# Rework of the HGRN2 score products, their masks and the deferred schedule of the even layer

A Trainium2 kernel in Tile, reviewed for correctness before it was run.

## The reference

~~~python
import jax, jax.numpy as jnp
from jax import lax
import numpy as np
D_MODEL = 2048
BATCH = 1
SEQ = 256
DEPTH = 2
N_EVEN = (DEPTH + 1) // 2
N_ODD = DEPTH // 2
BRANCH = D_MODEL
MIX_WIDTH = 2 * BRANCH
A_HEAD_DIM = 128
A_HEADS = BRANCH // A_HEAD_DIM
A_CHUNK = 32
B_GROUPS = 8
B_GROUP_DIM = BRANCH // B_GROUPS
C_CONV = 3
D_HEAD_DIM = 64
D_HEADS = BRANCH // D_HEAD_DIM
D_GROUPS = 4
D_HPG = D_HEADS // D_GROUPS
D_STATE = 128
D_CONV = 3
D_CHUNK = 64
D_XBC = BRANCH + 2 * D_GROUPS * D_STATE
EPS = 1e-6
EV_SIZES = (BRANCH, BRANCH, BRANCH, BRANCH, BRANCH, BRANCH, BRANCH)
OD_SIZES = (BRANCH, BRANCH, BRANCH, BRANCH, BRANCH, D_XBC, 2 * D_HEADS)
EV_COLS = sum(EV_SIZES)
OD_COLS = sum(OD_SIZES)
kernel_name = "hybrid_hgrn2_fnet_shortconv_ssd_encoder"
def rms_norm(x, w):
    xf = x.astype(jnp.float32)
    y = xf * lax.rsqrt(jnp.mean(xf * xf, axis=-1, keepdims=True) + EPS) * w.astype(jnp.float32)
    return y.astype(x.dtype)
def split_cols(t, sizes):
    idx = np.cumsum(np.array(sizes))[:-1].tolist()
    return jnp.split(t, idx, axis=-1)
def flip(t):
    return t[:, ::-1]
def centred_dwconv(u, w):
    k_w = w.shape[0]
    pad = k_w // 2
    length = u.shape[1]
    up = jnp.pad(u, ((0, 0), (pad, pad), (0, 0)))
    y = up[:, 0:length] * w[0]
    for k in range(1, k_w):
        y = y + up[:, k:k + length] * w[k]
    return y
def gla_chunked(q, k, v, logf):
    bn, length, h, dk = q.shape
    dv = v.shape[-1]
    nc = length // A_CHUNK
    chunks = lambda t: jnp.moveaxis(t.reshape(bn, nc, A_CHUNK, h, t.shape[-1]), 1, 0)
    mask = jnp.tril(jnp.ones((A_CHUNK, A_CHUNK), dtype=bool))
    def step(state, inp):
        qc, kc, vc, gc = inp
        b = jnp.cumsum(gc, axis=1)
        b_last = b[:, -1:]
        q_in = qc * jnp.exp(b)
        k_in = kc * jnp.exp(-b)
        scores = jnp.where(mask, jnp.einsum('bihk,bjhk->bhij', q_in, k_in), 0.0)
        o = (jnp.einsum('bhij,bjhv->bihv', scores, vc)
             + jnp.einsum('bihk,bhkv->bihv', q_in, state))
        k_end = kc * jnp.exp(b_last - b)
        state = (jnp.exp(b_last[:, 0])[..., None] * state
                 + jnp.einsum('bjhk,bjhv->bhkv', k_end, vc))
        return state, o
    s0 = jnp.zeros((bn, h, dk, dv), q.dtype)
    _, o = lax.scan(step, s0, (chunks(q), chunks(k), chunks(v), chunks(logf)))
    return jnp.moveaxis(o, 0, 1).reshape(bn, length, h, dv)
def hgrn2_mixer(a_q, a_i, a_ff, a_fb, lb, norm_w):
    bn, length, _ = a_q.shape
    heads = lambda t: t.astype(jnp.float32).reshape(bn, length, A_HEADS, A_HEAD_DIM)
    q, v = heads(a_q), heads(a_i)
    lb = lb.astype(jnp.float32).reshape(A_HEADS, A_HEAD_DIM)
    def gates(zf):
        z = heads(zf)
        logf = jnp.log(lb + (1.0 - lb) * jax.nn.sigmoid(z))
        key = (1.0 - lb) * jax.nn.sigmoid(-z)
        return key, logf
    k_f, g_f = gates(a_ff)
    k_b, g_b = gates(a_fb)
    o = (gla_chunked(q, k_f, v, g_f)
         + flip(gla_chunked(flip(q), flip(k_b), flip(v), flip(g_b))))
    o = o * lax.rsqrt(jnp.mean(o * o, axis=-1, keepdims=True) + EPS)
    return (o.reshape(bn, length, BRANCH) * norm_w.astype(jnp.float32)).astype(a_q.dtype)
def fourier_mixer(u, fw, fb):
    bn, length, _ = u.shape
    ug = u.astype(jnp.float32).reshape(bn, length, B_GROUPS, B_GROUP_DIM)
    mixed = jnp.fft.fft2(ug, axes=(1, 3), norm="ortho").real
    y = jnp.einsum('blgc,gcd->blgd', mixed, fw.astype(jnp.float32)).reshape(bn, length, BRANCH)
    return (y + fb.astype(jnp.float32)).astype(u.dtype)
def ssd_chunked(x, dt, a, bm, cm):
    bn, length, g, hg, p = x.shape
    n = bm.shape[-1]
    nc = length // D_CHUNK
    chunks = lambda t: jnp.moveaxis(t.reshape(bn, nc, D_CHUNK, *t.shape[2:]), 1, 0)
    mask = jnp.tril(jnp.ones((D_CHUNK, D_CHUNK), dtype=bool))[None, :, :, None, None]
    def step(state, inp):
        xc, dtc, bc, cc = inp
        acum = jnp.cumsum(dtc * a, axis=1)
        decay = jnp.exp(jnp.where(mask, acum[:, :, None] - acum[:, None, :], -jnp.inf))
        xdt = xc * dtc[..., None]
        cb = jnp.einsum('bign,bjgn->bijg', cc, bc)
        y = jnp.einsum('bijg,bijgh,bjghp->bighp', cb, decay, xdt)
        y = y + jnp.einsum('bign,bghpn->bighp', cc, state) * jnp.exp(acum)[..., None]
        to_end = jnp.exp(acum[:, -1:] - acum)
        state = (state * jnp.exp(acum[:, -1])[..., None, None]
                 + jnp.einsum('bjgn,bjgh,bjghp->bghpn', bc, to_end, xdt))
        return state, y
    s0 = jnp.zeros((bn, g, hg, p, n), x.dtype)
    _, y = lax.scan(step, s0, (chunks(x), chunks(dt), chunks(bm), chunks(cm)))
    return jnp.moveaxis(y, 0, 1).reshape(bn, length, g, hg, p)
def ssd_mixer(d_xbc, d_dt, d_z, conv_w, conv_b, dt_bias, a_log, d_skip, norm_w):
    bn, length, _ = d_xbc.shape
    xbc = jax.nn.silu(centred_dwconv(d_xbc, conv_w) + conv_b).astype(jnp.float32)
    xs, bm, cm = split_cols(xbc, (BRANCH, D_GROUPS * D_STATE, D_GROUPS * D_STATE))
    xs = xs.reshape(bn, length, D_GROUPS, D_HPG, D_HEAD_DIM)
    bm = bm.reshape(bn, length, D_GROUPS, D_STATE)
    cm = cm.reshape(bn, length, D_GROUPS, D_STATE)
    dt = jax.nn.softplus(d_dt.astype(jnp.float32).reshape(bn, length, 2, D_HEADS)
                         + dt_bias.astype(jnp.float32))
    dt = dt.reshape(bn, length, 2, D_GROUPS, D_HPG)
    a = (-jnp.exp(a_log.astype(jnp.float32))).reshape(2, D_GROUPS, D_HPG)
    y = (ssd_chunked(xs, dt[:, :, 0], a[0], bm, cm)
         + flip(ssd_chunked(flip(xs), flip(dt[:, :, 1]), a[1], flip(bm), flip(cm))))
    y = y + xs * d_skip.astype(jnp.float32).reshape(D_GROUPS, D_HPG)[..., None]
    y = y.reshape(bn, length, BRANCH) * jax.nn.silu(d_z.astype(jnp.float32))
    return rms_norm(y, norm_w).astype(d_z.dtype)
def even_layer(h, w_in, w_out, lb, hgrn_nw, fw, fb):
    a_q, a_i, a_ff, a_fb, a_g, b_u, b_g = split_cols(h @ w_in, EV_SIZES)
    a_out = hgrn2_mixer(a_q, a_i, a_ff, a_fb, lb, hgrn_nw) * jax.nn.silu(a_g)
    b_out = fourier_mixer(b_u, fw, fb) * jax.nn.silu(b_g)
    return jnp.concatenate([a_out, b_out], axis=-1) @ w_out
def odd_layer(h, w_in, w_out, sconv_w, conv_w, conv_b, dt_bias, a_log, d_skip, ssd_nw):
    c_in, c_b, c_c, c_g, d_z, d_xbc, d_dt = split_cols(h @ w_in, OD_SIZES)
    c_out = c_b * centred_dwconv(c_c * c_in, sconv_w) * jax.nn.silu(c_g)
    d_out = ssd_mixer(d_xbc, d_dt, d_z, conv_w, conv_b, dt_bias, a_log, d_skip, ssd_nw)
    return jnp.concatenate([c_out, d_out], axis=-1) @ w_out
def setup_inputs(seed: int = 0) -> dict:
    key = jax.random.key(seed)
    ks = jax.random.split(key, 18)
    f32 = jnp.float32
    nrm = lambda k, shape, s: jax.random.normal(k, shape, f32) * s
    dt_init = jnp.exp(jax.random.uniform(ks[14], (N_ODD, 2, D_HEADS), f32)
                      * (np.log(0.1) - np.log(0.001)) + np.log(0.001))
    return {
        "x": nrm(ks[0], (BATCH, SEQ, D_MODEL), 1.0),
        "norm_w": 1.0 + nrm(ks[1], (DEPTH, D_MODEL), 0.02),
        "final_norm_w": 1.0 + nrm(ks[2], (D_MODEL,), 0.02),
        "ev_w_in": nrm(ks[3], (N_EVEN, D_MODEL, EV_COLS), D_MODEL ** -0.5),
        "ev_w_out": nrm(ks[4], (N_EVEN, MIX_WIDTH, D_MODEL), MIX_WIDTH ** -0.5),
        "hgrn_lb_logits": nrm(ks[5], (DEPTH + 1, BRANCH), 0.1),
        "hgrn_norm_w": 1.0 + nrm(ks[6], (N_EVEN, BRANCH), 0.02),
        "fnet_w": nrm(ks[7], (N_EVEN, B_GROUPS, B_GROUP_DIM, B_GROUP_DIM), B_GROUP_DIM ** -0.5),
        "fnet_b": nrm(ks[8], (N_EVEN, BRANCH), 0.01),
        "od_w_in": nrm(ks[9], (N_ODD, D_MODEL, OD_COLS), D_MODEL ** -0.5),
        "od_w_out": nrm(ks[10], (N_ODD, MIX_WIDTH, D_MODEL), MIX_WIDTH ** -0.5),
        "sconv_w": nrm(ks[11], (N_ODD, C_CONV, BRANCH), C_CONV ** -0.5),
        "ssd_conv_w": nrm(ks[12], (N_ODD, D_CONV, D_XBC), D_CONV ** -0.5),
        "ssd_conv_b": nrm(ks[13], (N_ODD, D_XBC), 0.01),
        "ssd_dt_bias": dt_init + jnp.log(-jnp.expm1(-dt_init)),
        "ssd_a_log": jnp.log(jax.random.uniform(ks[15], (N_ODD, 2, D_HEADS), f32, 1.0, 16.0)),
        "ssd_d": 1.0 + nrm(ks[16], (N_ODD, D_HEADS), 0.1),
        "ssd_norm_w": 1.0 + nrm(ks[17], (N_ODD, BRANCH), 0.02),
    }
def reference(x, norm_w, final_norm_w, ev_w_in, ev_w_out, hgrn_lb_logits, hgrn_norm_w,
              fnet_w, fnet_b, od_w_in, od_w_out, sconv_w, ssd_conv_w, ssd_conv_b,
              ssd_dt_bias, ssd_a_log, ssd_d, ssd_norm_w):
    lower_bounds = jnp.cumsum(jax.nn.softmax(hgrn_lb_logits.astype(jnp.float32), axis=0), axis=0)
    for layer in range(DEPTH):
        h = rms_norm(x, norm_w[layer])
        if layer % 2 == 0:
            e = layer // 2
            x = x + even_layer(h, ev_w_in[e], ev_w_out[e], lower_bounds[layer],
                               hgrn_norm_w[e], fnet_w[e], fnet_b[e])
        else:
            o = layer // 2
            x = x + odd_layer(h, od_w_in[o], od_w_out[o], sconv_w[o], ssd_conv_w[o],
                              ssd_conv_b[o], ssd_dt_bias[o], ssd_a_log[o], ssd_d[o],
                              ssd_norm_w[o])
    return rms_norm(x, final_norm_w)
_drawn_inputs = setup_inputs
def setup_inputs(seed=0):
    import zlib
    import numpy as np
    out = dict(_drawn_inputs(seed))
    spreads = {}
    factors = {'final_norm_w': 7.647,
     'hgrn_norm_w': 5.823,
     'fnet_b': 25.534,
     'ssd_conv_b': 7.334,
     'ssd_norm_w': 19.548}
    for name, (base, spread) in spreads.items():
        noise = np.random.default_rng([zlib.crc32(name.encode()), seed]).standard_normal(out[name].shape)
        drawn = base * np.exp(spread * noise) if base else spread * noise
        out[name] = __import__('jax').numpy.asarray(drawn.astype(out[name].dtype))
    for name, factor in factors.items():
        out[name] = (out[name] * factor).astype(out[name].dtype)
    return out
~~~

## The kernel before

This version passed the check below.

~~~python
from contextlib import ExitStack
import numpy as np
import concourse.bass as bass
from concourse import mybir
from concourse._compat import with_exitstack
F32 = mybir.dt.float32
F32R = mybir.dt.float32r
U32 = mybir.dt.uint32
AF = mybir.ActivationFunctionType
ALU = mybir.AluOpType
ADD, SUB, MUL, MIN, MAX = ALU.add, ALU.subtract, ALU.mult, ALU.min, ALU.max
P = 128
D = 2048
L = 256
KT = D // P
EPS = 1e-6
NC, NS = P + 1, P - 1
BIG = 2.0 ** 62
TINY = 2.0 ** -62
PCOL = {}
_n = 0
for _k, _w in (("nw0", 16), ("nw1", 16), ("fnw", 16), ("lb0", 16), ("lb1", 16), ("lb2", 16),
               ("hnw", 16), ("fb", 16), ("sc0", 16), ("sc1", 16), ("sc2", 16), ("cw0", 24),
               ("cw1", 24), ("cw2", 24), ("cb", 24), ("dsk", 16), ("snw", 16), ("f0", 16), ("f128", 16),
               ("dtb", 1), ("alog", 1)):
    PCOL[_k] = _n
    _n += _w
NPAR = -(-_n // 32) * 32
CCOL = {}
_n = 0
for _k, _w in (("ident", 128), ("o2048", 128)):
    CCOL[_k] = _n
    _n += _w
NCON = _n
ACOL = {}
_n = 0
for _k, _w in (("rf", 256), ("rb", 256), ("mf", 128), ("mb", 128), ("ml", 128),
               ("tc", 256), ("cl", 2 * NC), ("sl", 2 * NS)):
    ACOL[_k] = _n
    _n += _w
NACON = _n
def sub(t, off, dims):
    return bass.AP(t.tensor, t.offset + off, [t.ap[0]] + [tuple(d) for d in dims])
@with_exitstack
def encoder_kernel(ctx: ExitStack, tc, xT, xN, w_ev, w_evo, w_od, w_odo, fw, fnr, par, con, acon, tric, outN):
    nc = tc.nc
    V, S, PE = nc.vector, nc.scalar, nc.tensor
    cpool = ctx.enter_context(tc.tile_pool(name="cpool", bufs=1))
    wpool = ctx.enter_context(tc.tile_pool(name="wpool", bufs=1))
    tp = ctx.enter_context(tc.tile_pool(name="tp", bufs=1))
    sp = ctx.enter_context(tc.tile_pool(name="sp", bufs=1))
    ps = ctx.enter_context(tc.tile_pool(name="ps", bufs=1, space=bass.MemoryType.PSUM))
    dpool = ctx.enter_context(tc.tile_pool(name="dpool", bufs=1, space=bass.MemoryType.DRAM))
    S.preload_act_table_set("natural_log_exp_and_others")
    sp.tile([P, 56], F32, tag="fill", name="fill")
    parT = cpool.tile([P, NPAR], F32, tag="par", name="parT")
    conT = cpool.tile([P, NCON], F32, tag="con", name="conT")
    xx = cpool.tile([P, KT, 2, L], F32R, tag="xx", name="xx")
    mm = cpool.tile([P, 2 * KT, 2, L], F32R, tag="mm", name="mm")
    epsT = sp.tile([P, 1], F32, tag="eps", name="epsT")
    x1d = dpool.tile([2, P, D], F32, tag="x1d", name="x1d")
    rd = dpool.tile([64, L], F32, tag="rd", name="rd")
    def pcol(name, i):
        return parT[:, PCOL[name] + i:PCOL[name] + i + 1]
    def ccon(name):
        return conT[:, CCOL[name]:CCOL[name] + 128]
    lpool, N2, NPM = [], 8, 4
    def t1(name, n=L):
        return tp.tile([P, n], F32, tag="t1", name=name, bufs=18)
    def t2(name, shape=(2, L)):
        return lpool[0].tile([P, *shape], F32, tag="t2", name=name, bufs=N2)
    def psum(tag, name, bufs, shape=(512,)):
        return ps.tile([P, *shape], F32, tag=tag, name=name, bufs=bufs)
    def pmain(name):
        return psum("pm", name, NPM)
    def paux(name, shape=(512,)):
        return psum("px", name, 8 - NPM, shape)
    halves = [(src, i, h) for src, n in ((w_ev, 112), (w_evo, 32), (w_od, 105), (w_odo, 32))
              for i in range(n) for h in range(2)]
    n = 2 * (112 + 32)
    halves[n + 1], halves[n + 2] = halves[n + 2], halves[n + 1]
    loaded, ready, waiting = {}, {}, []
    state = {"load": 0, "next": 0, "use": 0}
    HK = KT // 2
    NRAW, NHL, AHEAD = 5, 3, 4
    endp = []
    def load():
        n = state["load"]
        state["load"] = n + 1
        src, i, h = halves[n]
        raw = wpool.tile([P, HK * P], F32, tag=f"raw{n % NRAW}", name=f"raw{n}")
        nc.sync.dma_start(out=raw, in_=src[i][:, h * HK * P:(h + 1) * HK * P])
        loaded[n] = raw
    def fetch():
        n = state["next"]
        state["next"] = n + 1
        if n >= state["load"]:
            load()
        raw = loaded.pop(n)
        kept = n - (len(halves) - 8)
        i = n % NHL if kept < 0 else kept % (2 * NHL)
        pool = wpool if i < NHL else endp[0]
        hi = pool.tile([P, HK * P], F32R, tag=f"hi{i}", name=f"hi{n}")
        lo = pool.tile([P, HK * P], F32R, tag=f"lo{i}", name=f"lo{n}")
        S.activation(hi, raw, AF.Copy)
        V.tensor_tensor(lo, raw, hi.bitcast(F32), SUB)
        ready[n] = (hi, lo)
    def later(n, fn):
        waiting.append((state["use"] + n, len(waiting), fn))
    def due(upto):
        while True:
            now = [w for w in waiting if w is not None and w[0] <= upto]
            if not now:
                return
            w = min(now)
            waiting[w[1]] = None
            w[2]()
    def flush():
        due(1 << 30)
    def half():
        n = state["use"]
        due(n)
        while state["next"] <= min(n + AHEAD, len(halves) - 1):
            fetch()
        state["use"] = n + 1
        return ready.pop(n)
    def gemm_half(out, a, k0, first, last):
        hi, lo = half()
        for k in range(HK):
            PE.matmul(out, lhsT=hi[:, k * P:(k + 1) * P], rhs=a[:, k0 + k].rearrange("p s n -> p (s n)"),
                      start=(first and k == 0), stop=False)
        for k in range(HK):
            PE.matmul(out[:, :L], lhsT=lo[:, k * P:(k + 1) * P], rhs=a[:, k0 + k, 0], start=False,
                      stop=(last and k == HK - 1))
    def gemm(out, a):
        for h in range(2):
            gemm_half(out, a, h * HK, h == 0, h == 1)
    def tproduct(outs, a, k0, n, lag=0):
        def one(b, u, w2, parts):
            for part in parts:
                for k in range(2):
                    for s_ in range(2 - part):
                        PE.matmul(outs[b], lhsT=a[:, k0 + 2 * u + k, s_, b * P:(b + 1) * P],
                                  rhs=w2[part][:, k * 4 * P:(k + 1) * 4 * P],
                                  start=(u == 0 and part == 0 and k == 0 and s_ == 0),
                                  stop=(u == n - 1 and part == 1 and k == 1))
        kept = []
        for u in range(n + lag):
            if u < n:
                kept.append(half())
            if lag:
                for b, v in ((0, u), (1, u - lag)):
                    if 0 <= v < n:
                        one(b, v, kept[v], (0, 1))
            else:
                for part in range(2):
                    for b in range(2):
                        one(b, u, kept[u], (part,))
    def proj(name):
        p = pmain(name)
        gemm(p, xx)
        return p
    def total(name, p):
        u = t1(f"{name}_u")
        S.activation(u, p[:, L:], AF.Copy)
        V.tensor_tensor(u, p[:, :L], u, ADD)
        return u
    def scaled(out, name, p, by):
        n = out.shape[0]
        V.tensor_tensor(out, total(name, p)[:n], by[:n], MUL)
    def split_by(dst, src, w=None):
        if w is None:
            S.activation(dst[:, 0], src, AF.Copy)
            V.tensor_tensor(dst[:, 1], src, dst[:, 0].bitcast(F32), SUB)
        else:
            S.activation(dst[:, 0], src, AF.Copy, scale=w)
            V.scalar_tensor_tensor(dst[:, 1], src, w, dst[:, 0].bitcast(F32), MUL, SUB)
    def rsqrt(name, ms, n):
        pool = tp if n > 8 else sp
        r = pool.tile([P, n], F32, tag=f"rs{n}", name=f"{name}_r", bufs=2)
        t = pool.tile([P, n], F32, tag=f"rs{n}", name=f"{name}_t", bufs=2)
        S.activation(t, ms, AF.Ln, bias=epsT)
        S.activation(r, t, AF.Exp, scale=-0.5)
        V.tensor_tensor(t, r, r, MUL)
        V.scalar_tensor_tensor(t, ms, EPS, t, ADD, MUL)
        V.tensor_scalar(t, t, -0.5, 1.5, MUL, ADD)
        o = pool.tile([P, n], F32, tag=f"{name}_rs", name=f"{name}_rs")
        V.tensor_tensor(o, r, t, MUL)
        return o
    def row_rstd(name, sq):
        p = paux(f"{name}_ms")
        PE.matmul(p[:, :L], lhsT=ccon("o2048"), rhs=sq, start=True, stop=True)
        return rsqrt(name, p[:, :L], L)
    def silu(name, z):
        e = t1(f"{name}_e")
        S.activation(e, z, AF.Exp, scale=-1.0)
        V.tensor_scalar(e, e, BIG, None, MIN)
        S.activation(e, e, AF.Ln, bias=1.0)
        S.activation(e, e, AF.Exp, scale=-1.0)
        V.tensor_tensor(e, e, z, MUL)
        return e
    lay = ExitStack()
    ap_ = lay.enter_context(tc.tile_pool(name="ap", bufs=1))
    lpool.append(ap_)
    nc.sync.dma_start(out=parT, in_=par)
    V.memset(epsT, EPS)
    xcs = []
    for c in range(8):
        if c % 2 == 0:
            load()
        xc = t2(f"x{c}")
        nc.sync.dma_start(out=xc, in_=xT[:, 2 * c:2 * c + 2, :])
        xcs.append(xc)
    for c in range(8):
        if c % 2 == 0:
            fetch()
        for k in range(2):
            split_by(xx[:, 2 * c + k], xcs[c][:, k, :], pcol("nw0", 2 * c + k))
    rs = {}
    def norm0():
        for c in range(8):
            S.activation(xcs[c], xcs[c], AF.Square)
        for n in (4, 2, 1):
            for c in range(n):
                V.tensor_tensor(xcs[c], xcs[c], xcs[c + n], ADD)
        rs["sq"] = t1("sq_x")
        V.tensor_tensor(rs["sq"], xcs[0][:, 0, :], xcs[0][:, 1, :], ADD)
    def norm0b():
        sqs = rs["sq"]
        rs[0] = row_rstd("n0", sqs)
        pt = paux("n0_tok")
        for b in range(2):
            PE.matmul(pt[:, b:b + 1], lhsT=sqs[:, b * P:(b + 1) * P], rhs=ccon("o2048")[:, 0:1],
                      start=True, stop=True)
        rs["tok"] = rsqrt("n0t", pt[:, 0:2], 2)
    later(5, norm0)
    later(8, norm0b)
    with lay:
        acT = ap_.tile([P, NACON], F32, tag="acon", name="acT")
        later(3, lambda: nc.sync.dma_start(out=conT, in_=con))
        later(8, lambda: nc.sync.dma_start(out=acT, in_=acon))
        def ac(name, n):
            return acT[:, ACOL[name]:ACOL[name] + n]
        lbT = sp.tile([P, 16], F32, tag="lb", name="lbT")
        omT = sp.tile([P, 16], F32, tag="om", name="omT")
        g3 = [parT[:, PCOL[f"lb{i}"]:PCOL[f"lb{i}"] + 16] for i in range(3)]
        lbm = sp.tile([P, 16], F32, tag="lbm", name="lbm")
        lbe = sp.tile([P, 3, 16], F32, tag="lbe", name="lbe")
        V.tensor_tensor(lbm, g3[0], g3[1], MAX)
        V.tensor_tensor(lbm, lbm, g3[2], MAX)
        for i in range(3):
            V.tensor_tensor(lbe[:, i, :], g3[i], lbm, SUB)
        S.activation(lbe, lbe, AF.Exp)
        V.tensor_tensor(lbm, lbe[:, 1, :], lbe[:, 2, :], ADD)
        V.tensor_tensor(omT, lbe[:, 0, :], lbm, ADD)
        V.reciprocal(omT, omT)
        V.tensor_tensor(lbT, lbe[:, 0, :], omT, MUL)
        V.tensor_scalar(omT, lbT, -1.0, 1.0, MUL, ADD)
        T1 = [ap_.tile([P, 2, P], F32, tag=f"T1{i}", name=f"T1_{i}") for i in range(2)]
        T2 = [ap_.tile([P, 2, P], F32, tag=f"T2{i}", name=f"T2_{i}") for i in range(2)]
        for t in T1 + T2:
            nc.gpsimd.memset(t, 0.0)
        def hgrn(h, q, Z, v, vo):
            E = t2(f"E{h}")
            S.activation(E, Z, AF.Exp, scale=-1.0)
            V.tensor_scalar(E, E, BIG, None, MIN)
            SG = t2(f"S{h}")
            S.activation(SG, E, AF.Ln, bias=1.0)
            S.activation(SG, SG, AF.Exp, scale=-1.0)
            V.tensor_tensor(E, E, SG, MUL)
            G = t2(f"G{h}")
            S.activation(G, SG, AF.Ln, bias=lbT[:, h:h + 1], scale=omT[:, h:h + 1])
            B = t2(f"B{h}")
            V.tensor_tensor_scan(B[:, 0, :], ac("rf", L), G[:, 0, :], 0.0, MUL, ADD)
            V.tensor_tensor_scan(B[:, 1, ::-1], ac("rb", L)[:, ::-1], G[:, 1, ::-1], 0.0, MUL, ADD)
            DD = t2(f"D{h}")
            V.tensor_tensor(DD.rearrange("p d (c t) -> p d c t", t=64),
                            B.rearrange("p d (c t) -> p d c t", t=64),
                            sub(B, 31, [(257, 2), (64, 4), (0, 64)]), SUB)
            sm = sp.tile([P, 8], F32, tag="sm8", name=f"sm{h}", bufs=2)
            V.tensor_tensor(sm.rearrange("p (d c) -> p d c", d=2), sub(B, 63, [(193, 2), (64, 4)]),
                            sub(B, 31, [(257, 2), (64, 4)]), SUB)
            ar = sp.tile([P, 16], F32, tag="ar", name=f"ar{h}", bufs=2)
            V.tensor_copy(sub(ar, 0, [(2, 2), (1, 2)]), sub(B, 288, [(128, 2), (-193, 2)]))
            V.tensor_copy(sub(ar, 4, [(2, 2), (1, 2)]), sub(sm, 0, [(2, 2), (5, 2)]))
            V.tensor_copy(sub(ar, 9, [(1, 2)]), sub(B, 352, [(-193, 2)]))
            V.tensor_tensor(sub(ar, 8, [(3, 2)]), sub(B, 288, [(-65, 2)]), sub(B, 320, [(-129, 2)]), ADD)
            V.tensor_copy(sub(ar, 13, [(1, 2)]), sub(sm, 1, [(5, 2)]))
            V.tensor_tensor(sub(ar, 12, [(3, 2)]), sub(sm, 0, [(7, 2)]), sub(B, 127, [(257, 2)]), ADD)
            S.activation(ar, ar, AF.Exp)
            DQ = t2(f"DQ{h}")
            S.activation(DQ, DD, AF.Exp)
            S.activation(DD, DD, AF.Exp, scale=-1.0)
            V.tensor_tensor(DQ, DQ, q.unsqueeze(1).to_broadcast([P, 2, L]), MUL)
            V.scalar_tensor_tensor(DD, E, omT[:, h:h + 1], DD, MUL, MUL)
            Q64, K64 = t1(f"q64_{h}"), t1(f"k64_{h}")
            Q28, K28 = t1(f"q28_{h}"), t1(f"k28_{h}")
            for o, src, off, s1, s2, col in ((Q64, DQ, 256, 128, -192, 0), (K64, DD, 0, 128, 320, 4),
                                             (Q28, DQ, 256, -128, 64, 8), (K28, DD, 0, 384, 64, 12)):
                V.tensor_tensor(o.rearrange("p (a b t) -> p a b t", a=2, b=2),
                                sub(src, off, [(s1, 2), (s2, 2), (1, 64)]),
                                sub(ar, col, [(2, 2), (1, 2), (0, 64)]), MUL)
            r = {}
            def scores():
                pa = paux(f"sa{h}", (4, P))
                pb = paux(f"sb{h}", (4, P))
                for b in range(2):
                    c = slice(b * P, (b + 1) * P)
                    PE.matmul(pa[:, b, :], lhsT=DD[:, 0, c], rhs=DQ[:, 0, c], start=True, stop=True)
                    PE.matmul(pa[:, 2 + b, :], lhsT=DD[:, 1, c], rhs=DQ[:, 1, c], start=True, stop=True)
                for b in range(2):
                    c = slice(b * P, (b + 1) * P)
                    n = slice((1 - b) * P, (2 - b) * P)
                    PE.matmul(pb[:, b, :], lhsT=K64[:, c], rhs=Q64[:, c], start=True, stop=True)
                    PE.matmul(pb[:, 3 - b, :], lhsT=K28[:, c], rhs=Q28[:, n], start=True, stop=True)
                a, bb = T1[h % 2], T2[h % 2]
                msk = lambda n: ac(n, P).bitcast(U32).unsqueeze(1).to_broadcast([P, 2, P])
                V.copy_predicated(a, msk("mf"), pa[:, 0:2, :])
                V.copy_predicated(bb, msk("mb"), pa[:, 2:4, :])
                V.copy_predicated(a, msk("ml"), pb[:, 0:2, :])
                ST = t2(f"ST{h}", (4, P))
                S.activation(ST[:, 1:3, :], pb[:, 2:4, :], AF.Copy)
                V.tensor_tensor(ST[:, 0:4:3, :], a, bb, ADD)
                r["ST"] = ST
            def values():
                po = paux(f"po{h}", (2, P))
                for i in range(2):
                    for j in range(2):
                        PE.matmul(po[:, i, :], lhsT=r["ST"][:, 2 * i + j, :], rhs=v[:, j, vo:vo + P],
                                  start=(j == 0), stop=(j == 1))
                ss = sp.tile([P, 2], F32, tag="ss", name=f"ss{h}", bufs=2)
                on = t1(f"on{h}")
                for i in range(2):
                    S.activation(on[:, i * P:(i + 1) * P], po[:, i, :], AF.Square, accum_out=ss[:, i:i + 1])
                S.activation(ss, ss, AF.Ln, bias=epsT, scale=1.0 / P)
                S.activation(ss, ss, AF.Exp, scale=-0.5)
                for i in range(2):
                    S.activation(on[:, i * P:(i + 1) * P], po[:, i, :], AF.Copy, scale=ss[:, i:i + 1])
                r["on"] = on
            def norm():
                pt = paux(f"pt{h}", (2, P))
                for i in range(2):
                    PE.transpose(pt[:, i, :], r["on"][:, i * P:(i + 1) * P], ccon("ident"))
                r["o"] = pt.rearrange("p i n -> p (i n)")
            later(6, scores)
            later(10, values)
            later(12, norm)
            return r
        def evac(name, p):
            z = t1(name)
            scaled(z, name, p, rs[0])
            return z
        def fourier(g, pu):
            fwT = ap_.tile([P, 2, L], F32, tag="fw", name=f"fw{g}", bufs=2)
            nc.sync.dma_start(out=fwT, in_=fw[g])
            fd = sp.tile([P, 2], F32, tag="fd", name=f"fd{g}", bufs=2)
            V.tensor_tensor(fd, parT[:, PCOL["f128"] + 2 * g:PCOL["f128"] + 2 * g + 2],
                            parT[:, PCOL["f0"] + 2 * g:PCOL["f0"] + 2 * g + 2], SUB)
            fwf = t2(f"fwf{g}")
            V.tensor_tensor(fwf[:, 0, :], fwT[:, 0, :], fwT[:, 1, :], ADD)
            V.tensor_tensor(fwf[:, 1, :], fwT[:, 1, :], fwT[:, 0, :], SUB)
            U = t2(f"U{g}")
            for k in range(2):
                scaled(U[:, k, :], f"U{g}_{k}", pu[k], rs[0])
            F = t2(f"F{g}")
            V.tensor_tensor(F[:, 0, :], U[:, 0, :], U[:, 1, :], ADD)
            V.tensor_tensor(F[:, 1, :], U[:, 0, :], U[:, 1, :], SUB)
            tcv = ac("tc", 256)
            clv, slv = ac("cl", 2 * NC).rearrange("p (b n) -> p b n", b=2), ac("sl", 2 * NS).rearrange("p (b n) -> p b n", b=2)
            r = {}
            def channels():
                pp = paux(f"fp{g}", (2, 2, P))
                for lp in range(2):
                    for cp in range(2):
                        PE.matmul(pp[:, lp, cp, :], lhsT=F[:, cp, lp * P:(lp + 1) * P],
                                  rhs=tcv[:, cp * P:(cp + 1) * P], start=True, stop=True)
                Pt = t2(f"fP{g}", (2, 2, 2, 64))
                for lp in range(2):
                    S.activation(Pt[:, lp].rearrange("p h c n -> p c h n"),
                                 pp[:, lp].rearrange("p c (h n) -> p c h n", h=2), AF.Copy)
                r["P"] = Pt
            def positions():
                pm = paux(f"fm{g}")
                for o, n, h, tab, one in ((0, NC, 0, clv, False), (NC, NS, 1, slv, False), (L, NC, 1, clv, True)):
                    for lb in range(2):
                        w = r["P"][:, lb].rearrange("p h c n -> p h (c n)")[:, h, :]
                        if one:
                            w = w[:, 0:1].to_broadcast([P, P])
                        PE.matmul(pm[:, o:o + n], lhsT=w, rhs=tab[:, lb, :], start=(lb == 0), stop=(lb == 1))
                M = t1(f"fM{g}")
                S.activation(M, pm[:, :L], AF.Copy)
                V.memset(M[0:1, NC:L], 0.0)
                y = t2(f"fY{g}")
                for db in range(2):
                    S.activation(y[:, db, 0:NC], pm[:, L:L + NC], AF.Identity, bias=pcol("fb", 2 * g + db),
                                 scale=fd[:, db:db + 1])
                r["M"], r["y"] = M, y
            def mapped():
                M = r["M"]
                py = paux(f"fy{g}", (2, L))
                for db in range(2):
                    d = slice(db * P, (db + 1) * P)
                    PE.matmul(py[:, db, :NC], lhsT=fwf[:, 0, d], rhs=M[:, :NC], start=True, stop=True)
                    PE.matmul(py[:, db, NC:], lhsT=fwf[:, 1, d], rhs=M[:, NC:L], start=True, stop=True)
                y = r["y"]
                V.tensor_tensor(y[:, :, 0:NC], y[:, :, 0:NC], py[:, :, :NC], ADD)
                for db in range(2):
                    r[db] = y[:, db, :]
                V.tensor_tensor(y[:, :, L - 1:P:-1], y[:, :, 1:P], py[:, :, NC:], SUB)
                V.tensor_tensor(y[:, :, 1:P], y[:, :, 1:P], py[:, :, NC:], ADD)
            later(2, channels)
            later(4, positions)
            later(5, mapped)
            return r
        for hp in range(8):
            if hp % 2 == 0:
                pv = [pmain(f"pv{hp}_{b}") for b in range(2)]
                for u in range(8):
                    hi, lo = half()
                    for k in range(2):
                        for b in range(2):
                            for n, (s_, w) in enumerate(((0, hi), (0, lo), (1, hi))):
                                PE.matmul(pv[b], lhsT=xx[:, 2 * u + k, s_, b * P:(b + 1) * P],
                                          rhs=w[:, k * 4 * P:(k + 1) * 4 * P], start=(u == 0 and k == 0 and n == 0),
                                          stop=(u == 7 and k == 1 and n == 2))
                due(state["use"])
                v = ap_.tile([P, 2, 4 * P], F32, tag="v", name=f"v{hp}", bufs=2)
                for b in range(2):
                    V.tensor_scalar(v[:, b, :], pv[b], rs["tok"][:, b:b + 1], None, MUL)
            heads = []
            for i in range(2):
                h = 2 * hp + i
                q = evac(f"q{h}", proj(f"pq{h}"))
                Z = t2(f"Z{h}")
                for d in range(2):
                    scaled(Z[:, d, :], f"Z{h}_{d}", proj(f"pz{h}_{d}"), rs[0])
                heads.append(hgrn(h, q, Z, v, (h % 4) * P))
            four = fourier(hp, [proj(f"pu{hp}_{k}") for k in range(2)])
            def gate_a(h, s, o):
                V.scalar_tensor_tensor(s, s, pcol("hnw", h), o["o"], MUL, MUL)
                split_by(mm[:, h], s)
            def gate_b(n, s, y, k):
                V.tensor_tensor(s, s, y[k], MUL)
                split_by(mm[:, n], s)
            for i in range(2):
                h = 2 * hp + i
                z = evac(f"gz{h}", proj(f"pg{h}"))
                later(2 * i + 2, lambda h=h, s=silu(f"gs{h}", z), o=heads[i]: gate_a(h, s, o))
            for k in range(2):
                z = evac(f"bz{hp}_{k}", proj(f"pbg{hp}_{k}"))
                later(0, lambda n=16 + 2 * hp + k, s=silu(f"bs{hp}_{k}", z), k=k, y=four: gate_b(n, s, y, k))
    flush()
    ss1 = sp.tile([P, 2, 4], F32, tag="ss1", name="ss1")
    ones = cpool.tile([P, P], F32, tag="ones", name="ones")
    nc.gpsimd.memset(ones, 1.0)
    op = ctx.enter_context(tc.tile_pool(name="op", bufs=1))
    def tok(name, bufs=4):
        return op.tile([P, 4 * P], F32, tag="tok", name=name, bufs=bufs)
    def x1_channels(g, x1):
        for j in range(4):
            m = 4 * g + j
            pt = paux(f"x1t{m}", (2, P))
            for b in range(2):
                PE.transpose(pt[:, b, :], x1[b][:, j * P:(j + 1) * P], ccon("ident"))
            split_by(xx[:, m], pt.rearrange("p b n -> p (b n)"), pcol("nw1", m))
    for g in range(4):
        x1 = []
        for b in range(2):
            xr = tok(f"xr{g}_{b}")
            nc.sync.dma_start(out=xr, in_=xN[b, :, g * 4 * P:(g + 1) * 4 * P])
            x1.append(xr)
        po = [pmain(f"o0_{g}_{b}") for b in range(2)]
        tproduct(po, mm, 0, 16)
        for b in range(2):
            V.tensor_tensor(x1[b], x1[b], po[b], ADD)
            nc.sync.dma_start(out=x1d[b, :, g * 4 * P:(g + 1) * 4 * P], in_=x1[b])
            s = tok(f"x1s{g}_{b}", 4)
            S.activation(s, x1[b], AF.Square, accum_out=ss1[:, b, g:g + 1])
        later(2, lambda g=g, x1=x1: x1_channels(g, x1))
    with ExitStack() as lay:
        bp = lay.enter_context(tc.tile_pool(name="bp", bufs=1))
        rs1q = bp.tile([P, L], F32, tag="rs1q", name="rs1q")
        tri = bp.tile([P, 2, P], F32, tag="tri", name="tri")
        nc.sync.dma_start(out=tri, in_=tric)
        def norm1():
            ms = sp.tile([P, 2], F32, tag="ms1", name="ms1")
            V.tensor_reduce(ms, ss1, mybir.AxisListType.X, ADD)
            V.tensor_scalar(ms, ms, 1.0 / D, None, MUL)
            r = rsqrt("n1", ms, 2)
            dia = t1("dia")
            for b in range(2):
                V.tensor_scalar(dia[:, b * P:(b + 1) * P], ccon("ident"), r[:, b:b + 1], None, MUL)
            rs["dia"] = dia
        def norm1b():
            p = paux("n1_bc")
            PE.matmul(p[:, :L], lhsT=ones, rhs=rs["dia"], start=True, stop=True)
            rs[1] = bp.tile([P, L], F32, tag="rs1", name="rs1")
            S.activation(rs[1], p[:, :L], AF.Copy)
            V.tensor_tensor(rs1q, rs[1], rs[1], MUL)
        later(1, norm1)
        later(3, norm1b)
        NPADS = 3
        pads = [sp.tile([P, L + 2], F32, tag=f"pad{i}", name=f"pad{i}") for i in range(NPADS)]
        for t in pads:
            nc.gpsimd.memset(sub(t, 0, [(L + 1, 2)]), 0.0)
        npad = [0]
        def pad():
            npad[0] += 1
            return pads[npad[0] % NPADS]
        def conv(name, pd, w, j, bias=None):
            y = t1(name)
            if bias is None:
                S.activation(y, pd[:, 1:L + 1], AF.Copy, scale=pcol(w + "1", j))
            else:
                S.activation(y, pd[:, 1:L + 1], AF.Identity, scale=pcol(w + "1", j), bias=bias)
            V.scalar_tensor_tensor(y, pd[:, 0:L], pcol(w + "0", j), y, MUL, ADD)
            V.scalar_tensor_tensor(y, pd[:, 2:L + 2], pcol(w + "2", j), y, MUL, ADD)
            return y
        def xbc(name, j, p=None):
            pd = pad()
            scaled(pd[:, 1:L + 1], f"p{name}", proj(f"p{name}") if p is None else p, rs[1])
            y = conv(name, pd, "cw", j, bias=pcol("cb", j))
            s = silu(f"{name}s", y)
            return s
        H2 = 64
        dtp, first_b = pmain("pdt"), pmain("pB0")
        for h in range(2):
            for out in (dtp, first_b):
                gemm_half(out, xx, h * HK, h == 0, h == 1)
        xd, ee, rr, r2, dt, la, sc, rw = [t1(f"dt_{n}")[:H2] for n in ("x", "e", "r", "r2", "dt", "la", "sc", "rw")]
        aneg = sp.tile([H2, 1], F32, tag="aneg", name="aneg")
        on = ones[:H2]
        nc.gpsimd.memset(rw, 0.0)
        def steps_a():
            V.tensor_scalar(xd, xd, parT[:H2, PCOL["dtb"]:PCOL["dtb"] + 1], None, ADD)
            V.tensor_scalar(ee, xd, -1.0, None, MUL)
            V.tensor_tensor(ee, ee, xd, MIN)
            S.activation(ee, ee, AF.Exp)
            S.activation(aneg, parT[:H2, PCOL["alog"]:PCOL["alog"] + 1], AF.Exp)
            V.tensor_scalar(rr, ee, 2.0, None, ADD)
            V.reciprocal(rr, rr)
            V.tensor_tensor(rr, rr, ee, MUL)
            V.tensor_tensor(r2, rr, rr, MUL)
            V.tensor_scalar(ee, r2, 2.0 / 17, 2.0 / 15, MUL, ADD)
        def steps_b(ns):
            for n in ns:
                V.tensor_tensor(ee, ee, r2, MUL)
                V.tensor_scalar(ee, ee, 2.0 / n, None, ADD)
        def steps_c():
            V.tensor_tensor(ee, ee, rr, MUL)
            V.scalar_tensor_tensor(dt, xd, 0.0, ee, MAX, ADD)
            V.tensor_scalar(la, dt, aneg, -1.0, MUL, MUL)
            V.tensor_tensor_scan(sc[:, P:L], on, la[:, P:L], 0.0, MUL, ADD)
            V.tensor_tensor_scan(sc[:, P - 1::-1], on, la[:, P - 1::-1], 0.0, MUL, ADD)
            V.tensor_copy(rw[:32, P:L], sc[:32, P:L])
            V.tensor_scalar(rw[:32, 0:P - 1], sc[:32, 1:P], -1.0, None, MUL)
            V.tensor_scalar(rw[32:H2, P + 1:L], sc[32:H2, P:L - 1], -1.0, None, MUL)
            V.tensor_copy(rw[32:H2, 0:P], sc[32:H2, 0:P])
            nc.sync.dma_start(out=rd, in_=rw)
        scaled(xd, "dt", dtp, rs[1])
        DT = 14
        later(DT - 8, steps_a)
        for i, ns in enumerate(((13,), (11, 9), (7, 5), (3, 1))):
            later(DT - 6 + i, lambda ns=ns: steps_b(ns))
        later(DT, steps_c)
        ldt = bp.tile([P, 2, H2], F32, tag="ldt", name="ldt")
        bj = bp.tile([P, 2, H2], F32, tag="bj", name="bj")
        def steps():
            pr = paux("dt_t", (2, 2, H2))
            for b in range(2):
                c = slice(b * P, (b + 1) * P)
                PE.transpose(pr[:, 0, b, :], rw[:, c], ccon("ident")[:H2, :H2])
                PE.transpose(pr[:, 1, b, :], dt[:, c], ccon("ident")[:H2, :H2])
            V.tensor_scalar(ldt, pr[:, 1, :, :], TINY, None, MAX)
            S.activation(ldt, ldt, AF.Ln)
            V.tensor_tensor(bj, ldt, pr[:, 0, :, :], SUB)
        later(DT + 4, steps)
        sqd = bp.tile([P, L], F32, tag="sqd", name="sqd")
        def ssd_pair(t, cb, xs):
            r = {}
            def weights():
                px = paux(f"xt{t}", (2, P))
                for b in range(2):
                    PE.transpose(px[:, b, :], xs[:, b * P:(b + 1) * P], ccon("ident"))
                xj = t1(f"xj{t}")
                S.activation(xj, px.rearrange("p b n -> p (b n)"), AF.Copy)
                r["x"] = xj
                for i in range(2):
                    h = 2 * t + i
                    ab = bp.tile([P, 2, L], F32, tag="ab", name=f"ab{h}", bufs=4)
                    for d in range(2):
                        nc.sync.dma_start(out=ab[:, d, :], in_=rd[32 * d + h:32 * d + h + 1, :].partition_broadcast(P))
                    e = bp.tile([P, 768], F32, tag="e3", name=f"e{h}", bufs=4)
                    for o, n, src, b, d in ((0, 256, ab[:, 0, :], 0, 0), (256, 256, ab[:, 1, :], 1, 1),
                                            (512, 128, ab[:, 1, 0:P], 0, 1), (640, 128, ab[:, 0, P:L], 1, 0)):
                        c = 32 * d + h
                        V.tensor_scalar(e[:, o:o + n], src, bj[:, b, c:c + 1], ldt[:, b, c:c + 1], ADD, MIN)
                    S.activation(e, e, AF.Exp)
                    V.tensor_tensor(e, e, cb, MUL)
                    dg = sub(e, 0, [(384, 2), (1, P)])
                    V.tensor_tensor(dg, dg, e[:, 512:768].rearrange("p (b n) -> p b n", b=2), ADD)
                    r[i] = e
            def outputs():
                py = paux(f"py{t}")
                for i in range(2):
                    for b in range(2):
                        PE.matmul(py[64 * i:64 * i + 64, :L], lhsT=r["x"][:, b * P + 64 * i:b * P + 64 * i + 64],
                                  rhs=r[i][:, b * L:(b + 1) * L], start=(b == 0), stop=(b == 1))
                V.scalar_tensor_tensor(xs, xs, pcol("dsk", t), py[:, :L], MUL, ADD)
                V.tensor_tensor(xs, xs, r["z"], MUL)
                s = t1(f"ysq{t}")
                S.activation(s, xs, AF.Square)
                if t == 0:
                    V.tensor_copy(sqd, s)
                else:
                    V.tensor_tensor(sqd, sqd, s, ADD)
                split_by(mm[:, KT + t], xs, pcol("snw", t))
            later(6, weights)
            later(11, outputs)
            return r
        def gconv(t):
            ci = t1(f"ci{t}")
            scaled(ci, f"pci{t}", proj(f"pci{t}"), rs1q)
            pd = pad()
            scaled(pd[:, 1:L + 1], f"pcc{t}", proj(f"pcc{t}"), ci)
            y = conv(f"cv{t}", pd, "sc", t)
            b_ = t1(f"cb_{t}")
            scaled(b_, f"pcb{t}", proj(f"pcb{t}"), rs[1])
            V.tensor_tensor(y, y, b_, MUL)
            z = t1(f"cz{t}")
            scaled(z, f"pcg{t}", proj(f"pcg{t}"), rs[1])
            s = silu(f"cs{t}", z)
            V.tensor_tensor(s, s, y, MUL)
            split_by(mm[:, t], s)
        for g in range(4):
            Bt = xbc(f"B{g}", 16 + g, first_b if g == 0 else None)
            Ct = xbc(f"C{g}", 20 + g)
            cb = bp.tile([P, 768], F32, tag="cb", name=f"cb{g}", bufs=2)
            def products(g=g, Bt=Bt, Ct=Ct, cb=cb):
                pc = [paux(f"cb{g}_{b}") for b in range(2)]
                for b in range(2):
                    PE.matmul(pc[b][:, :L], lhsT=Bt[:, b * P:(b + 1) * P], rhs=Ct, start=True, stop=True)
                for o, b, c, m in ((0, 0, 0, 0), (128, 0, P, None), (256, 1, 0, None), (384, 1, P, 1),
                                   (512, 0, 0, 1), (640, 1, P, 0)):
                    if m is None:
                        S.activation(cb[:, o:o + P], pc[b][:, c:c + P], AF.Copy)
                    else:
                        V.tensor_tensor(cb[:, o:o + P], pc[b][:, c:c + P], tri[:, m, :], MUL)
            later(4, products)
            for t in range(4 * g, 4 * g + 4):
                if t == 0:
                    gconv(t)
                xs = xbc(f"x{t}", t)
                pair = ssd_pair(t, cb, xs)
                z = t1(f"z{t}")
                scaled(z, f"pz{t}", proj(f"pz{t}"), rs[1])
                pair["z"] = silu(f"zs{t}", z)
                if t > 0:
                    gconv(t)
        flush()
        pt = paux("nd_tok")
        for b in range(2):
            PE.matmul(pt[:, b:b + 1], lhsT=sqd[:, b * P:(b + 1) * P], rhs=ccon("o2048")[:, 0:1], start=True, stop=True)
        rsd = rsqrt("nd", pt[:, 0:2], 2)
    fin = ctx.enter_context(tc.tile_pool(name="fin", bufs=1))
    xf = cpool.tile([P, KT, 2, L], F32, tag="xx", name="xf").rearrange("p a b c -> p (a b c)")
    x2, fnT = xf[:, :2 * D].rearrange("p (b n) -> p b n", b=2), xf[:, 2 * D:3 * D]
    nc.sync.dma_start(out=fnT, in_=fnr.partition_broadcast(P))
    endp.append(fin)
    ss2 = sp.tile([P, 2, 4], F32, tag="ss2", name="ss2")
    cols = lambda g: slice(g * 4 * P, (g + 1) * 4 * P)
    def close(g, b):
        v = x2[:, b, cols(g)]
        V.tensor_tensor(v, v, pC[b], ADD)
        s = tok(f"x2s{g}_{b}")
        S.activation(s, v, AF.Square, accum_out=ss2[:, b, g:g + 1])
        if g < 3:
            V.tensor_tensor(v, v, fnT[:, cols(g)], MUL)
            return
        ms = sp.tile([P, 1], F32, tag="ms2", name=f"ms2_{b}", bufs=2)
        V.tensor_reduce(ms, ss2[:, b, :], mybir.AxisListType.X, ADD)
        V.tensor_scalar(ms, ms, 1.0 / D, None, MUL)
        r = rsqrt(f"n2_{b}", ms, 1)
        V.scalar_tensor_tensor(v, v, r, fnT[:, cols(3)], MUL, MUL)
        nc.sync.dma_start(out=outN[b, :, cols(3)], in_=v)
        for e in range(3):
            w = x2[:, b, cols(e)]
            if e == 1:
                V.tensor_scalar(w, w, r, None, MUL)
            else:
                S.activation(w, w, AF.Copy, scale=r)
            nc.sync.dma_start(out=outN[b, :, cols(e)], in_=w)
    for g in range(4):
        pD = [pmain(f"oD{g}_{b}") for b in range(2)]
        pC = [pmain(f"oC{g}_{b}") for b in range(2)]
        for b in range(2):
            nc.sync.dma_start(out=x2[:, b, cols(g)], in_=x1d[b, :, cols(g)])
        tproduct(pD, mm, KT, 8)
        for b in range(2):
            v = x2[:, b, cols(g)]
            V.scalar_tensor_tensor(v, pD[b], rsd[:, b:b + 1], v, MUL, ADD)
        tproduct(pC, mm, 0, 8, lag=3 if g == 3 else 0)
        for b in range(2):
            close(g, b)
def cols_tile(w):
    K, N = w.shape
    return np.ascontiguousarray(w.reshape(K // P, P, N // P, P).transpose(2, 1, 0, 3)).reshape(N // P, P, K)
def constants():
    con = np.zeros((P, NCON), np.float32)
    i = np.arange(P)
    con[:, CCOL["ident"]:CCOL["ident"] + P] = np.eye(P)
    con[:, CCOL["o2048"]:CCOL["o2048"] + P] = 1.0 / D
    tri = np.ascontiguousarray(np.stack([i[:, None] <= i[None, :], i[:, None] >= i[None, :]], axis=1)
                               .astype(np.float32))
    ac = np.zeros((P, NACON), np.float32)
    t = np.arange(L)
    ac[:, ACOL["rf"]:ACOL["rf"] + L] = t % 64 != 0
    ac[:, ACOL["rb"]:ACOL["rb"] + L] = t % 64 != 63
    same = (i[:, None] // 64) == (i[None, :] // 64)
    ac[:, ACOL["mf"]:ACOL["mf"] + P] = same & (i[:, None] <= i[None, :])
    ac[:, ACOL["mb"]:ACOL["mb"] + P] = same & (i[:, None] >= i[None, :])
    ac[:, ACOL["ml"]:ACOL["ml"] + P] = ~same
    m = np.arange(P)
    ang = lambda f: 2 * np.pi * ((m[:, None] * np.asarray(f)[None, :]) % L) / L
    ev, od = np.arange(0, P, 2), np.arange(1, P, 2)
    ce, se, alt = np.cos(ang(ev)), np.sin(ang(ev)), (-1.0) ** m
    ce[:, 0], se[:, 0] = (1 + alt) / 2, (alt - 1) / 2
    put = lambda n, v: ac.__setitem__((slice(None), slice(ACOL[n], ACOL[n] + v.shape[1])), v / 16)
    put("tc", np.concatenate([ce, se, np.cos(ang(od)), np.sin(ang(od))], axis=1))
    pos = lambda lb, f: 2 * np.pi * (((m + lb * P)[:, None] * f[None, :]) % L) / L
    put("cl", np.concatenate([np.cos(pos(lb, np.arange(0, NC))) for lb in range(2)], axis=1))
    put("sl", np.concatenate([np.sin(pos(lb, np.arange(1, P))) for lb in range(2)], axis=1))
    return con, ac, tri
def kernel(**inputs):
    import concourse.bacc as _bacc
    import concourse.tile as _tile
    from concourse.bass_utils import run_bass_kernel_spmd as _run
    a = {k: np.asarray(v) for k, v in inputs.items()}
    col = lambda v: np.ascontiguousarray(v.reshape(-1, P).T)
    padc = lambda v: np.concatenate([v.reshape(-1), np.zeros(P - v.size, v.dtype)]).reshape(P, 1)
    xT = np.ascontiguousarray(a["x"][0].T.reshape(KT, P, L).transpose(1, 0, 2))
    sc, cw, lb = a["sconv_w"][0], a["ssd_conv_w"][0], a["hgrn_lb_logits"]
    par = np.concatenate(
        [col(a["norm_w"][0]), col(a["norm_w"][1]), col(a["final_norm_w"]), col(lb[0]), col(lb[1]), col(lb[2]),
         col(a["hgrn_norm_w"][0]), col(a["fnet_b"][0]), col(sc[0]), col(sc[1]), col(sc[2]), col(cw[0]),
         col(cw[1]), col(cw[2]), col(a["ssd_conv_b"][0]), col(np.repeat(a["ssd_d"][0], 64)),
         col(a["ssd_norm_w"][0]), col(a["fnet_w"][0][:, 0]), col(a["fnet_w"][0][:, P]), padc(a["ssd_dt_bias"]), padc(a["ssd_a_log"])], axis=1)
    par = np.pad(par, ((0, 0), (0, NPAR - par.shape[1])))
    w = a["ev_w_in"][0]
    B = cols_tile(w)
    q, i_, ff, fb, g, u, bg = (B[16 * n:16 * n + 16] for n in range(7))
    ev = []
    for hp in range(8):
        if hp % 2 == 0:
            v = w[:, D + 256 * hp:D + 256 * hp + 512].reshape(4, 4, P, 512).transpose(0, 2, 1, 3).reshape(4, P, D)
            ev += list(v)
        for h in (2 * hp, 2 * hp + 1):
            ev += [q[h], ff[h], fb[h]]
        ev += [u[2 * hp], u[2 * hp + 1], g[2 * hp], g[2 * hp + 1], bg[2 * hp], bg[2 * hp + 1]]
    w_ev = np.stack(ev)
    w = a["od_w_in"][0]
    B = cols_tile(np.concatenate([w, np.zeros((D, 64), w.dtype)], axis=1))
    ci, cb, cc, cg, z, xs = (B[16 * n:16 * n + 16] for n in range(6))
    bm, cm, dt = B[96:100], B[100:104], B[104]
    od = [dt]
    for g in range(4):
        od += [bm[g], cm[g]]
        for t in range(4 * g, 4 * g + 4):
            c = [ci[t], cc[t], cb[t], cg[t]]
            od += c + [xs[t], z[t]] if t == 0 else [xs[t], z[t]] + c
    w_od = np.stack(od)
    def outs(w, order):
        B = w.reshape(2, 4, 4, P, 4, 512).transpose(4, 0, 1, 3, 2, 5)[:, order]
        return np.ascontiguousarray(B).reshape(2 * KT, P, D)
    w_evo = outs(a["ev_w_out"][0], [0, 1])
    w_odo = outs(a["od_w_out"][0], [1, 0])
    lo_ = np.concatenate([np.arange(0, P, 2), np.arange(1, P, 2)])
    hi_ = np.where(lo_ == 0, P, L - lo_)
    fwr = np.ascontiguousarray(np.stack([a["fnet_w"][0][:, lo_], a["fnet_w"][0][:, hi_]], axis=2))
    con, acon, tric = constants()
    xN = np.ascontiguousarray(a["x"][0].reshape(2, P, D))
    fnr = np.ascontiguousarray(a["final_norm_w"].reshape(1, D))
    host = {"xT": xT, "xN": xN, "w_ev": w_ev, "w_evo": w_evo, "w_od": w_od, "w_odo": w_odo,
            "fw": fwr, "fnr": fnr, "par": par, "con": con, "acon": acon, "tric": tric}
    nc = _bacc.Bacc("TRN2", target_bir_lowering=False, num_devices=1)
    arrays, args = {}, []
    for name, v in host.items():
        arrays[f"in_{name}"] = v
        args.append(nc.dram_tensor(f"in_{name}", v.shape, mybir.dt.from_np(v.dtype), kind="ExternalInput").ap())
    args.append(nc.dram_tensor("out_0", (2, P, D), F32, kind="ExternalOutput").ap())
    with _tile.TileContext(nc) as tc:
        encoder_kernel(tc, *args)
    r = _run(nc, [arrays], core_ids=[0])
    o = r.results[0]["out_0"]
    return np.ascontiguousarray(o).reshape(1, L, D)
~~~

## The change

The chunk-local and cross-chunk scores of a 128-token block are computed as 64x64 products placed directly where they belong. One PSUM tile then holds the whole forward-slot matrix, and one predicated copy with a wider `mf` mask replaces two. The `ml` mask and half of the `sb` tile disappear, and only the 64x64 blocks that the masks select are multiplied. The deferred steps (`values`, `norm`, `positions`, `mapped` and the gates) are spaced out so that the tensor engine waits less for their inputs.

~~~diff
--- before.py
+++ after.py
@@ -33,9 +33,9 @@
     _n += _w
 NCON = _n
 ACOL = {}
 _n = 0
-for _k, _w in (("rf", 256), ("rb", 256), ("mf", 128), ("mb", 128), ("ml", 128),
+for _k, _w in (("rf", 256), ("rb", 256), ("mf", 128), ("mb", 128),
                ("tc", 256), ("cl", 2 * NC), ("sl", 2 * NS)):
     ACOL[_k] = _n
     _n += _w
 NACON = _n
@@ -302,25 +302,27 @@
                                 sub(ar, col, [(2, 2), (1, 2), (0, 64)]), MUL)
             r = {}
             def scores():
                 pa = paux(f"sa{h}", (4, P))
-                pb = paux(f"sb{h}", (4, P))
+                pb = paux(f"sb{h}", (2, P))
                 for b in range(2):
-                    c = slice(b * P, (b + 1) * P)
-                    PE.matmul(pa[:, b, :], lhsT=DD[:, 0, c], rhs=DQ[:, 0, c], start=True, stop=True)
-                    PE.matmul(pa[:, 2 + b, :], lhsT=DD[:, 1, c], rhs=DQ[:, 1, c], start=True, stop=True)
+                    for slot, k, q_, other in ((b, DD[:, 0, :], DQ[:, 0, :], 0), (b, K64, Q64, 1),
+                                               (2 + b, DD[:, 1, :], DQ[:, 1, :], 0)):
+                        for i in range(2):
+                            j = i ^ other
+                            PE.matmul(pa[64 * i:64 * i + 64, slot, 64 * j:64 * j + 64],
+                                      lhsT=k[:, b * P + 64 * i:b * P + 64 * i + 64],
+                                      rhs=q_[:, b * P + 64 * j:b * P + 64 * j + 64], start=True, stop=True)
                 for b in range(2):
                     c = slice(b * P, (b + 1) * P)
                     n = slice((1 - b) * P, (2 - b) * P)
-                    PE.matmul(pb[:, b, :], lhsT=K64[:, c], rhs=Q64[:, c], start=True, stop=True)
-                    PE.matmul(pb[:, 3 - b, :], lhsT=K28[:, c], rhs=Q28[:, n], start=True, stop=True)
+                    PE.matmul(pb[:, 1 - b, :], lhsT=K28[:, c], rhs=Q28[:, n], start=True, stop=True)
                 a, bb = T1[h % 2], T2[h % 2]
                 msk = lambda n: ac(n, P).bitcast(U32).unsqueeze(1).to_broadcast([P, 2, P])
                 V.copy_predicated(a, msk("mf"), pa[:, 0:2, :])
                 V.copy_predicated(bb, msk("mb"), pa[:, 2:4, :])
-                V.copy_predicated(a, msk("ml"), pb[:, 0:2, :])
                 ST = t2(f"ST{h}", (4, P))
-                S.activation(ST[:, 1:3, :], pb[:, 2:4, :], AF.Copy)
+                S.activation(ST[:, 1:3, :], pb[:, 0:2, :], AF.Copy)
                 V.tensor_tensor(ST[:, 0:4:3, :], a, bb, ADD)
                 r["ST"] = ST
             def values():
                 po = paux(f"po{h}", (2, P))
@@ -342,10 +344,10 @@
                 for i in range(2):
                     PE.transpose(pt[:, i, :], r["on"][:, i * P:(i + 1) * P], ccon("ident"))
                 r["o"] = pt.rearrange("p i n -> p (i n)")
             later(6, scores)
-            later(10, values)
-            later(12, norm)
+            later(10 if h % 2 else 12, values)
+            later(12 if h % 2 else 16, norm)
             return r
         def evac(name, p):
             z = t1(name)
             scaled(z, name, p, rs[0])
@@ -408,10 +410,10 @@
                     r[db] = y[:, db, :]
                 V.tensor_tensor(y[:, :, L - 1:P:-1], y[:, :, 1:P], py[:, :, NC:], SUB)
                 V.tensor_tensor(y[:, :, 1:P], y[:, :, 1:P], py[:, :, NC:], ADD)
             later(2, channels)
-            later(4, positions)
-            later(5, mapped)
+            later(6, positions)
+            later(8, mapped)
             return r
         for hp in range(8):
             if hp % 2 == 0:
                 pv = [pmain(f"pv{hp}_{b}") for b in range(2)]
@@ -444,12 +446,12 @@
                 split_by(mm[:, n], s)
             for i in range(2):
                 h = 2 * hp + i
                 z = evac(f"gz{h}", proj(f"pg{h}"))
-                later(2 * i + 2, lambda h=h, s=silu(f"gs{h}", z), o=heads[i]: gate_a(h, s, o))
+                later(4, lambda h=h, s=silu(f"gs{h}", z), o=heads[i]: gate_a(h, s, o))
             for k in range(2):
                 z = evac(f"bz{hp}_{k}", proj(f"pbg{hp}_{k}"))
-                later(0, lambda n=16 + 2 * hp + k, s=silu(f"bs{hp}_{k}", z), k=k, y=four: gate_b(n, s, y, k))
+                later(2 - 2 * k, lambda n=16 + 2 * hp + k, s=silu(f"bs{hp}_{k}", z), k=k, y=four: gate_b(n, s, y, k))
     flush()
     ss1 = sp.tile([P, 2, 4], F32, tag="ss1", name="ss1")
     ones = cpool.tile([P, P], F32, tag="ones", name="ones")
     nc.gpsimd.memset(ones, 1.0)
@@ -716,11 +718,10 @@
     t = np.arange(L)
     ac[:, ACOL["rf"]:ACOL["rf"] + L] = t % 64 != 0
     ac[:, ACOL["rb"]:ACOL["rb"] + L] = t % 64 != 63
     same = (i[:, None] // 64) == (i[None, :] // 64)
-    ac[:, ACOL["mf"]:ACOL["mf"] + P] = same & (i[:, None] <= i[None, :])
+    ac[:, ACOL["mf"]:ACOL["mf"] + P] = ~same | (i[:, None] <= i[None, :])
     ac[:, ACOL["mb"]:ACOL["mb"] + P] = same & (i[:, None] >= i[None, :])
-    ac[:, ACOL["ml"]:ACOL["ml"] + P] = ~same
     m = np.arange(P)
     ang = lambda f: 2 * np.pi * ((m[:, None] * np.asarray(f)[None, :]) % L) / L
     ev, od = np.arange(0, P, 2), np.arange(1, P, 2)
     ce, se, alt = np.cos(ang(ev)), np.sin(ang(ev)), (-1.0) ** m
~~~

## The check

The check is the build for the chip, then a run in the instruction-level simulator with its race detector on. The run must end, and the outputs must be finite and agree with the reference within bounds. The ways it can end:

A. it passes
B. a data race: two accesses to the same memory (SBUF, PSUM or DRAM) that nothing orders, a PSUM bank conflict among them
C. a semaphore race: a wait that different increments can meet, or an increment or clear that is not ordered with a wait and can change what the wait sees
D. deadlock or hang: instructions wait on each other for ever, whether the build finds the cycle, the simulator stops, or the run times out
E. NaN or inf turns up in an output or on the way
F. wrong values: finite, but they differ from the reference by more than the check allows
G. a read of memory that was never written or still holds another tile's data, or an access out of bounds
H. the build refuses the kernel: no space, an operand or instruction that the hardware rules do not allow, or a check of the builder such as low-precision accumulation
I. the chip stops the program with an error

## The review, before the run

**Coverage of `pa` (least trusted).** The tile `sa{h}` is `[P, 4, 128]`, one full PSUM bank.
- Slots 0 and 1 receive the diagonal blocks from `DD[:, 0]`/`DQ[:, 0]` (`other` = 0) and the off-diagonal blocks from `K64`/`Q64` (`other` = 1). All four 64x64 blocks are written.
- Slots 2 and 3 receive only `(2 + b, DD[:, 1, :], DQ[:, 1, :], 0)`, so i = j. Nothing writes `pa[0:64, 2:4, 64:128]` or `pa[64:128, 2:4, 0:64]`.
- The reader is unchanged: `V.copy_predicated(bb, msk("mb"), pa[:, 2:4, :])` takes all 128x128 of both slots. The mask `mb` is zero on the unwritten blocks, so the values never reach `T2`. The operand's access pattern still covers them.
- `start=True` does not help. By the Trainium skill's PSUM page it clears written-bits over the bank and quadrants, and leaves the data in bytes the matmul does not write.

**What those bytes hold.** `px` has four slots.
- In hp 0 the unwritten parts of `sa0` and `sa1` are probably NaN fill, because `n0_ms`, `n0_tok`, `sb` and `po` only reach columns 0 to 255. The predicate drops that NaN.
- Later in hp 0, `fp0` and `fy0` write all 512 columns and `fm0` writes up to column 384.
- From hp 1 on, some `sa{h}` lands on such a bank. The predicated copy then reads bytes that belong to an earlier tile, which the simulator refuses.
- The old kernel wrote every slot of `pa` in full and never met this.

**Block layout, checked.** `Q64` holds backward chunk 0, forward chunk 1, backward chunk 2, forward chunk 3. `K64` holds forward 0, backward 1, forward 2, backward 3. Key half i against query half 1-i gives the forward product above the diagonal and the backward one below. `mf = ~same | (i <= j)` selects both plus the forward triangle. Values are right.

**`pb`, checked.** The old slot `3 - b` is now `1 - b`, and `ST[:, 1:3]` reads `pb[:, 0:2]`. The mapping is the same and both slots are written in full.

**Operand rules, checked.** Outputs start at partition 0 or 64 with M = 64, as `py[64 * i:64 * i + 64, :L]` already did. K is 128, so no row tiles mix. Every product is a single start/stop group, so clearing another block's bits loses nothing.

**Schedule, checked.** Let U be `use` after the optional v projection.
- Head 0: scores U+12, values U+18, norm U+22. Its gate is registered at U+18 for U+22.
- Head 1: scores U+18, values U+22, norm U+24. Its gate is due U+24.
- Fourier: channels U+18, positions U+22, mapped U+24. Both `gate_b` calls are due U+24.
- Ties go by registration index, so norm precedes `gate_a` and mapped precedes `gate_b`. `o["o"]` and `y[k]` exist when read.

**Slots, checked.**
- `px`: the longest-held tile is `pt0`, with `po1` and `fm` written before `gate_a` frees it. That is 3 of 4 live; `pt1` and `fy` follow.
- `t2`: within a pair the peak is 6 of 8 (`ST0`, `DD1`, `DQ1`, `fwf`, `U`, `F`), as before. `fwf` now lives to U+24, but no tile of the next pair is written before then.
- `t1`: about 10 of 18.
- `fd`, `ss` and `v` keep two buffers, and their readers finish within the pair or group.

No deadlock found.

**Ordering, checked.** There are no manual semaphores. Tile orders PE writes to the bank against the VectorE and ScalarE reads. `T1`/`T2` are still zeroed once and alternate by `h % 2`.

**Constants, checked.** `ml` is gone from `ACOL`, `constants()` and its only use. `NACON`, the host array and `acT` shrink together.

**Numerics, checked.** The selected products are unchanged. `T2` outside `mb` stays at its memset zero.

The remaining doubt is whether the simulator's read check honours the predicate. A check over the operand's bytes would not.

A 27%, B 2%, C 1%, D 3%, E 4%, F 3%, G 57%, H 2%, I 1%.

Forecast: G

## The result

The version read memory that it had not written, or went out of bounds.

~~~text
RuntimeError: Attempt to read data for psum tensor sa0_746 (id: 12) accessed memory that's partially uninitialized
~~~

## The repair

A later version passed the same check. Against the failing version:

~~~diff
--- before.py
+++ after.py
@@ -319,7 +319,9 @@
                 a, bb = T1[h % 2], T2[h % 2]
                 msk = lambda n: ac(n, P).bitcast(U32).unsqueeze(1).to_broadcast([P, 2, P])
                 V.copy_predicated(a, msk("mf"), pa[:, 0:2, :])
-                V.copy_predicated(bb, msk("mb"), pa[:, 2:4, :])
+                for i in range(2):
+                    c = slice(64 * i, 64 * i + 64)
+                    V.copy_predicated(bb[c, :, c], msk("mb")[c, :, c], pa[c, 2:4, c])
                 ST = t2(f"ST{h}", (4, P))
                 S.activation(ST[:, 1:3, :], pb[:, 0:2, :], AF.Copy)
                 V.tensor_tensor(ST[:, 0:4:3, :], a, bb, ADD)
~~~

## Why

The fault lies between the new matmul loop in `scores()` and a reader that was not narrowed with it. `pa = paux(f"sa{h}", (4, P))` has four slots of 128 by 128. The old loop wrote each slot with full 128 by 128 products. The new loop issues 64 by 64 products, 12 per head: two values of `b`, three products, two values of `i`.

Slots 0 and 1 get two products each, one with `other` equal to 0 and one with `other` equal to 1. `j = i ^ other` therefore takes both values for each `i`, and all four quarter blocks are written. Slots 2 and 3 get only `(2 + b, DD[:, 1, :], DQ[:, 1, :], 0)`, so `j` equals `i` and only the two diagonal blocks are written.

Nothing writes `pa[0:64, 2:4, 64:128]` or `pa[64:128, 2:4, 0:64]`. Per head 12 × 4096 = 49152 of 65536 elements are written. The missing 16384 are half of slots 2 and 3.

The reader stayed `V.copy_predicated(bb, msk("mb"), pa[:, 2:4, :])`. Its source covers all 32768 elements of the two slots. The `mb` mask is `same & (...)`, zero on the unwritten blocks, so none of those values would be stored. The access still names them, and the simulator judges the access.

`pa` has only two readers. The `mf` copy takes slots 0 and 1, which are full, so the `mb` copy is the one that trips. The tool names `sa0_746`. The name comes from `f"sa{h}"` with `h` = 0, so this is the first head of the first trip of `for hp in range(8)`. No reuse of a bank in a later trip is needed.

The repair replaces that one copy by two, with `c = slice(64 * i, 64 * i + 64)`, on `bb[c, :, c]`, `msk("mb")[c, :, c]` and `pa[c, 2:4, c]`. Each covers 64 partitions, two slots and 64 columns, exactly one diagonal block per slot. Every element read has been written.

This is a cure at the level of the access, since the unwritten bytes are no longer read. The result in `T2` is the same: the off-diagonal blocks were masked out before, and keep the zero of `nc.gpsimd.memset(t, 0.0)`.

The repaired version passes with everything else in the change intact. The `start=True` on each 64 by 64 matmul, the wider `mf` mask, the removal of `ml`, the two-slot `sb` tile and the new `later` delays are therefore not the cause, and the 64 by 64 matmuls fail the check only together with the wide reader.

Another repair would be to write the two missing blocks of each of slots 2 and 3 as well, with the full products the old kernel used. That would spend part of the work the change removes (not run in the new kernel).

The evidence does not settle which bank `sa0` occupied, or whether the checker keeps its record per tile or per byte of memory.

## On a chip

Probably only the checker objects. The Trainium skill's PSUM page says bytes that a matmul does not write keep their old data and stay readable by VectorE, and the code's `mb` mask is zero on those blocks, so `T2` should keep its zeros. This rests on that page and the code; no chip run is shown.

## The review in hindsight

The forecast was right, and the deciding step was the coverage count: "Nothing writes `pa[0:64, 2:4, 64:128]` or `pa[64:128, 2:4, 0:64]`", set against the unchanged reader, whose "access pattern still covers them".

Its account of when the refusal comes was off. It said of the first heads "The predicate drops that NaN", and placed the failure "From hp 1 on", on bytes of an earlier tile. The run stopped at `sa0` with "partially uninitialized".

The review assumed that the predicate excuses a read of fresh memory yet does not excuse a read of an earlier tile's bytes. Its own closing sentence, that a check over the operand's bytes would not honour the predicate, applies equally to head 0. Applied to never-written bytes as well as to an earlier tile's, it puts the refusal at the first `mb` copy and makes the history of the `px` banks unnecessary.

## What to carry to other kernels

When a producer is cut down to the blocks a mask selects, cut the consumer's access pattern to the same blocks. In this run the simulator's check took a predicated copy to read its whole source, even where the predicate is zero. Count the elements written per slot against the elements each reader names. Do this on the first trip, before reasoning about what reused slots hold.
